# A change to a kernel

A Trainium2 kernel in raw Bass. Each change is traced through the code before it is run; then its result is given, and at the end why.

## The inputs

From the reference program:

~~~python
D_MODEL = 1024
BATCH = 1
SEQ = 512
DEPTH = 2
CHUNK = 64
N_MIXERS = 4
GROUP_W = D_MODEL // N_MIXERS
RET_HEADS = 4
RET_DIM = GROUP_W // RET_HEADS
SWA_Q_HEADS = 4
SWA_KV_HEADS = 2
SWA_DIM = GROUP_W // SWA_Q_HEADS
SWA_WINDOW = 128
SWA_PREV_CHUNKS = SWA_WINDOW // CHUNK - 1
MLA_HEADS = 4
MLA_NOPE = GROUP_W // MLA_HEADS
MLA_ROPE = MLA_NOPE // 2
MLA_V = GROUP_W // MLA_HEADS
MLA_Q_RANK = 3 * GROUP_W // 4
MLA_KV_RANK = GROUP_W // 2
QBLOCK = 128
S5_GROUP_CH = 16
S5_GROUPS = GROUP_W // S5_GROUP_CH
S5_STATE = 64
XA_HEADS = 4
XA_DIM = D_MODEL // XA_HEADS
MEM_TOKENS = 256
PEER_HEADS = 8
PEER_NKEYS = 128
PEER_EXPERTS = PEER_NKEYS * PEER_NKEYS
PEER_TOPK = 16
PEER_HALF = 128
PEER_BLOCK = 128
ROPE_THETA = 10000.0
EPS = 1e-6
NEG = -1e30
RET_COLS = 4 * RET_HEADS * RET_DIM
SWA_COLS = SWA_Q_HEADS * SWA_DIM + 2 * SWA_KV_HEADS * SWA_DIM
MLA_COLS = MLA_Q_RANK + MLA_KV_RANK + MLA_ROPE
S5_COLS = GROUP_W
N_IN = RET_COLS + SWA_COLS + MLA_COLS + S5_COLS
~~~

The reference program's inputs, by name, type and shape:

~~~text
x: float32 [1, 512, 1024]
mem: float32 [1, 256, 1024]
positions: int32 [1, 512]
g_mix: float32 [2, 1024]
w_in: float32 [2, 1024, 2144]
swa_sinks: float32 [2, 4]
swa_gq: float32 [2, 64]
swa_gk: float32 [2, 64]
mla_g_cq: float32 [2, 192]
mla_g_ckv: float32 [2, 128]
mla_w_uq: float32 [2, 192, 384]
mla_w_ukv: float32 [2, 128, 512]
mla_gq: float32 [2, 96]
mla_gk: float32 [2, 96]
s5_a_re: float32 [2, 16, 64]
s5_a_im: float32 [2, 16, 64]
s5_log_dt: float32 [2, 16]
s5_b_re: float32 [2, 16, 64, 16]
s5_b_im: float32 [2, 16, 64, 16]
s5_c_re: float32 [2, 16, 16, 64]
s5_c_im: float32 [2, 16, 16, 64]
s5_d: float32 [2, 256]
s5_w_glu: float32 [2, 256, 512]
g_out: float32 [2, 1024]
w_out: float32 [2, 1024, 1024]
g_xa: float32 [2, 1024]
g_mem: float32 [2, 1024]
xa_wq: float32 [2, 1024, 1024]
xa_wk: float32 [2, 1024, 1024]
xa_wv: float32 [2, 1024, 1024]
xa_wo: float32 [2, 1024, 1024]
xa_gq: float32 [2, 256]
xa_gk: float32 [2, 256]
g_ffn: float32 [2, 1024]
peer_wq: float32 [2, 1024, 2048]
peer_keys: float32 [2, 8, 2, 128, 128]
peer_u: float32 [2, 16384, 1024]
peer_v: float32 [2, 16384, 1024]
~~~

## The kernel

This version passes the check below. Parts that the changes do not touch are left out, as marked.

~~~python
import math
import numpy as np
import concourse.bass as bass
from concourse import mybir
from contextlib import ExitStack
F32 = mybir.dt.float32
I32 = mybir.dt.int32
U32 = mybir.dt.uint32
F32R = mybir.dt.float32r
ALU = mybir.AluOpType
ACT = mybir.ActivationFunctionType
AX = mybir.AxisListType
P = 128
DM = 1024
SEQ = 512
DEPTH = 2
CHUNK = 64
GW = 256
KT = DM // P
TT = SEQ // P
HD = 64
NH = 4
MEM = 256
MT = MEM // P
Q_RANK, KV_RANK, ROPE = 192, 128, 32
MD = HD + ROPE
XD = 256
PH, TOPK, NKEY = 8, 16, 128
EPS = 1e-6
# ... lines 30 to 39 left out
    def one(self):
        self.n += 1
        return 1
def bcast(ap, axis, n):
    v = ap.unsqueeze(axis)
    shape = list(v.shape)
    shape[axis] = n
    return v.to_broadcast(shape)
# ... lines 48 to 51 left out
    def at(self, name):
        v = self.i[name][bass.ds(self.layer, 1)]
        axes = " ".join("abcde"[:len(v.shape) - 1])
        rest = axes[2:]
        return v.rearrange(f"o {axes} -> (o a) {rest}") if rest else v.rearrange("o a -> (o a)")
# ... lines 57 to 83 left out
def rotate(e, done, tl, o1, o2, x1, x2, c, s, t1, t2):
# ... lines 85 to 87 left out
    e.tensor_tensor(o1, t1, t2, ALU.subtract).then_inc(done, tl.one())
    e.wait_ge(done, tl.n)
    e.tensor_tensor(t1, x1, s, ALU.mult).then_inc(done, tl.one())
    e.tensor_tensor(t2, x2, c, ALU.mult).then_inc(done, tl.one())
    e.wait_ge(done, tl.n)
# ... lines 93 to 114 stand in the diff
def transpose_job(e, dst, srcs, ident, pe_jobs):
    for k, s in enumerate(srcs):
        m = e.transpose(dst[0:s.shape[1], k * P:(k + 1) * P], s, ident)
    m.then_inc(pe_jobs, 1)
def matmul_job(e, dst, pairs, pe_jobs):
    for k, (lhsT, rhs) in enumerate(pairs):
        m = e.matmul(dst, lhsT, rhs, start=(k == 0), stop=(k == len(pairs) - 1))
    m.then_inc(pe_jobs, 1)
def high_part(e, n, k, dst, pe_jobs, highs):
    e.wait_ge(pe_jobs, n + 1)
    e.activation(dst, k.bank[n % 8][:, :].rearrange("p (k t) -> p k t", k=4), ACT.Copy).then_inc(highs, 1)
def low_part(e, n, k, high, dst, highs, count, freed):
    e.wait_ge(highs, count)
    e.tensor_tensor(dst, k.bank[n % 8][:, :].rearrange("p (k t) -> p k t", k=4), high.bitcast(F32), ALU.subtract).then_inc(freed, 1)
def quarter(a, t, half):
    return a[:, half * 4:half * 4 + 4, t * P:(t + 1) * P]
class Stream:
    RAW, SPLIT = 4, 4
    def __init__(self, k, name, ctx, sems, blocks):
        self.k, self.blocks = k, blocks
        self.raw = k.sb(name + "_raw", [P, self.RAW, 512], ctx=ctx)
        self.high = k.sb(name + "_high", [P, self.SPLIT, 512], F32R, ctx=ctx)
        self.low = k.sb(name + "_low", [P, self.SPLIT, 512], F32R, ctx=ctx)
        self.rounded, self.split, self.used = sems[0:3]
        self.loaded = sems[3:3 + self.RAW]
    def load(self, e):
        for i in range(KT * len(self.blocks)):
            rows, col, width, _, _ = self.blocks[i // KT]
# ... lines 143 to 151 stand in the diff
                _, _, _, first, jobs = self.blocks[old // KT]
                e.wait_ge(pe_jobs, first + jobs)
            elif old >= 0:
                e.wait_ge(self.used, old // KT * (KT - 1) + old % KT + 1)
            e.activation(self.high[:, i % self.SPLIT, 0:width], self.raw[:, i % self.RAW, 0:width], ACT.Copy).then_inc(self.rounded, 1)
    def low_block(self, e, b):
        width = self.blocks[b][2]
        for i in range(KT * b, KT * (b + 1)):
            e.wait_ge(self.rounded, i + 1)
            e.tensor_tensor(self.low[:, i % self.SPLIT, 0:width], self.raw[:, i % self.RAW, 0:width],
                            self.high[:, i % self.SPLIT, 0:width].bitcast(F32), ALU.subtract).then_inc(self.split, 1)
    def multiply(self, e, b, high, low, columns, owners, freed, pe_jobs):
        _, _, width, first, jobs = self.blocks[b]
        for j in range(jobs):
            bank_free(e, first + j, owners, freed)
        for q in range(KT):
            i = KT * b + q
            e.wait_ge(self.split, i + 1)
            for j in range(jobs):
                some = slice(j * P, (j + 1) * P)
                dst = self.k.bank[(first + j) % 8]
                for m, (ours, theirs) in enumerate(((self.high, high), (self.low, high), (self.high, low))):
                    w, a = ours[:, i % self.SPLIT, :], theirs[:, q, :]
                    if columns:
                        mm = e.matmul(dst[:, 0:a.shape[1]], w[:, some], a, start=(q == 0 and m == 0), stop=(q == KT - 1 and m == 2))
                    else:
                        mm = e.matmul(dst[:, 0:width], a[:, some], w[:, 0:width], start=(q == 0 and m == 0), stop=(q == KT - 1 and m == 2))
                if q == KT - 1:
                    mm.then_inc(pe_jobs, 1)
            if q < KT - 1:
                mm.then_inc(self.used, 1)
class Unit:
    def __init__(self, scores, nk, scale, mask, sink, values, width, out):
        self.scores, self.nk, self.scale, self.mask, self.sink = scores, nk, scale, mask, sink
        self.values, self.width, self.out = values, width, out
RING = 3
def attend_owners(units):
    owners = []
# ... lines 190 to 199 left out
def attend_tensor(e, k, units, base, owners, freed, pe_jobs, p_ring, pt_ring, p_ready):
    for s in range(len(units) + 2):
# ... lines 202 to 211 left out
        if s >= 2:
            u, n = units[s - 2], base + attend_job(units, s, 2)
            bank_free(e, n, owners, freed)
            turned = base + attend_job(units, s - 1, 1)
# ... lines 216 to 218 left out
def attend_vector(e, k, units, base, owners, done, tl, pe_jobs, vector_freed, s_ring, m, negm, sums, rsum, esink,
                  s_ready, p_ready, sink_ready):
    for s in range(len(units) + 2):
        if s < len(units):
# ... lines 223 to 227 left out
            src, dst = k.bank[n % 8][:, 0:w], s_ring[:, s % RING, 0:w]
# ... lines 229 to 252 left out
def attend_scalar(e, k, units, base, pe_jobs, scalar_freed, s_ring, p_ring, pt_ring, negm, sums, esink,
                  s_ready, p_ready, sink_ready):
    for s in range(len(units) + 1):
        if s < len(units):
# ... lines 257 to 263 left out
            e.activation(p_ring[:, s % RING, 0:w], s_ring[:, s % RING, 0:w], ACT.Exp, bias=negm[:, s:s + 1],
                         accum_out=sums[:, s:s + 1]).then_inc(p_ready, 1)
        if s >= 1:
# ... lines 267 to 271 left out
            e.activation(pt_ring[:, (s - 1) % RING, 0:w], k.bank[n % 8][:, 0:w], ACT.Copy).then_inc(scalar_freed, 1)
def projection(k, z, uT, s5):
    nc, i = k.nc, k.i
    squares_ready, to_root, rooted, rows_ready, pe_jobs, vector_freed, scalar_freed, g_loaded, \
        par_loaded, vec, dt_ready, exp_ready, adt_ready, angle_ready, sine_ready, unit_ready, pool, highs = k.sems[:18]
    owners = ["V"] * 8 + ["A"] * 18
    freed = {"V": vector_freed, "A": scalar_freed}
    blocks = Z_BLOCKS + [(Z_TOK, GW)]
    with ExitStack() as c:
        g = k.sb("g_mix", [P, DM], ctx=c)
        xn = k.sb("xn", [P, TT, DM], ctx=c)
        hh, hl = (k.sb(n, [P, KT, SEQ], F32R, ctx=c) for n in ("m_hh", "m_hl"))
        ss, ms, rs = (k.sb(n, [P, 8], ctx=c) for n in ("ss", "ms", "rs"))
        w_in = k.at("w_in").rearrange("(k p) n -> p k n", p=P)
        stream = Stream(k, "m_w", c, k.sems[18:25], [(w_in, col, n, 8 + 4 * b, 4 if b < 4 else 2) for b, (col, n) in enumerate(blocks)])
# ... lines 287 to 290 left out
        q1, q2 = (k.sb(n, [P, 8, SEQ // 2], ctx=c) for n in ("s5_q1", "s5_q2"))
        with nc.Block() as block:
            @block.sync
            def _(e):
                for name, dst in (("s5_are", are), ("s5_aim", aim), ("s5_ldt", dt)):
                    e.dma_start(dst[:, :], k.at(name)).then_inc(par_loaded, 16)
# ... lines 297 to 299 left out
            def _(e):
                e.wait_ge(par_loaded, 48)
                e.activation(dt[:, :], dt[:, :], ACT.Exp).then_inc(dt_ready, 1)
                e.wait_ge(adt_ready, 1)
                e.activation(s5.mag[:, :], adt[:, :], ACT.Exp).then_inc(exp_ready, 1)
                e.wait_ge(angle_ready, 1)
                e.activation(s5.sn[:, :], red[:, :], ACT.Sin).then_inc(sine_ready, 1)
# ... lines 307 to 316 stand in the diff
                    for t in range(TT if b < 4 else 2):
                        n = 8 + 4 * b + t
                        e.wait_ge(pe_jobs, n + 1)
                        dst = z[:, t, col:col + width] if b < 4 else uT[:, t, :]
                        e.activation(dst, k.bank[n % 8][:, 0:dst.shape[1]], ACT.Copy).then_inc(scalar_freed, 1)
            @block.vector
            def _(e):
# ... lines 324 to 331 left out
                e.sem_inc(angle_ready)
# ... lines 333 to 337 left out
                e.reciprocal(den[:, :], den[:, :]).then_inc(done, tl.one())
# ... lines 339 to 355 left out
                e.tensor_tensor(t1[:, :], t1[:, :], t2[:, :], ALU.subtract).then_inc(done, tl.one())
# ... lines 357 to 366 left out
            def _(e):
                tl = Tally()
                E = s5.E
# ... lines 370 to 377 left out
                while n < SEQ:
                    pr, pi = (bcast(pw[:, at + x, :], 2, n) for x in range(2))
                    a, b = q1[:, :, 0:n], q2[:, :, 0:n]
                    er, ei = E[:, 0, :, 0:n], E[:, 1, :, 0:n]
                    for dst, u, v, op in ((0, pr, pi, ALU.subtract), (1, pi, pr, ALU.add)):
                        e.tensor_tensor(a, er, u, ALU.mult).then_inc(pool, tl.one())
                        e.tensor_tensor(b, ei, v, ALU.mult).then_inc(pool, tl.one())
                        e.wait_ge(pool, tl.n)
                        e.tensor_tensor(E[:, dst, :, n:2 * n], a, b, op).then_inc(pool, tl.one())
                        e.wait_ge(pool, tl.n)
                    if 2 * n < SEQ:
# ... lines 389 to 394 left out
                        e.tensor_tensor(pw[:, nxt, :], a, b, ALU.subtract).then_inc(pool, tl.one())
# ... lines 396 to 403 left out
            def _(e):
                for n in range(8):
                    t, half = n // 2, n % 2
                    e.wait_ge(rows_ready, t + 1)
                    transpose_job(e, k.bank[n], [xn[:, t, (half * 4 + q) * P:(half * 4 + q + 1) * P] for q in range(4)],
                                  k.ident[:, :], pe_jobs)
                e.wait_ge(vector_freed, 8)
                for b in range(len(blocks)):
                    stream.multiply(e, b, hh, hl, b == 4, owners, freed, pe_jobs)
        k.section_ends()
# ... lines 414 to 420 stand in the diff
        cz = k.sb("s5_cz", [P, 2, 8, P], ctx=c)
# ... lines 422 to 428 stand in the diff
        with nc.Block() as block:
            @block.sync
            def _(e):
                e.dma_start(b[:, :, :, :], k.at("s5_b")).then_inc(b_loaded, 16)
# ... lines 433 to 436 left out
            def _(e):
                def input_of(j):
                    if j >= 3:
                        e.wait_ge(bu_read, j - 2)
                    for part in range(2):
                        e.matmul(k.bank[2 * (j % 3) + part][:, :], b[:, part, j, :], uT[:, j // 4, :],
                                 start=True, stop=True).then_inc(pe_jobs, 1)
                e.wait_ge(b_loaded, 16)
                input_of(0)
                input_of(1)
                e.wait_ge(c_ready, 1)
# ... lines 448 to 454 stand in the diff
                    m.then_inc(y_done, 1)
                e.wait_ge(gelu_ready, 2)
                e.wait_ge(o_loaded, 32)
                e.wait_ge(bu_read, 8)
                for t in range(TT):
# ... lines 460 to 486 stand in the diff
                    e.scalar_tensor_tensor(out=a1[:, :] if q else a2[:, :], in0=uT[:, q, :], scalar=d[:, q:q + 1],
                                           in1=k.bank[6 + q][:, :], op0=ALU.mult, op1=ALU.add).then_inc(d_ready, 1)
                for t in range(TT):
                    e.wait_ge(sig_ready, t + 1)
                    e.tensor_tensor(y[:, t, 3, :], k.bank[t][:, 0:GW], sig[:, t, :], ALU.mult).then_inc(done, tl.one())
            @block.gpsimd
            def _(e):
                tl = Tally()
                e.wait_ge(c_loaded, 16)
                zr, zi = bcast(s5.zr[:, :], 2, P), bcast(s5.zi[:, :], 2, P)
                cr, ci = cc[:, 0, :, :], cc[:, 1, :, :]
                e.tensor_tensor(q1[:, :, :], cr, zr, ALU.mult).then_inc(pool, tl.one())
                e.tensor_tensor(q2[:, :, :], ci, zi, ALU.mult).then_inc(pool, tl.one())
                e.wait_ge(pool, tl.n)
                e.tensor_tensor(cz[:, 0, :, :], q1[:, :, :], q2[:, :, :], ALU.subtract).then_inc(pool, tl.one())
                e.wait_ge(pool, tl.n)
# ... lines 503 to 532 stand in the diff
                for t in range(TT):
                    e.wait_ge(pe_jobs, 16 + t + 1)
                    e.activation(sig[:, t, :], k.bank[t][:, GW:2 * GW], ACT.Sigmoid).then_inc(sig_ready, 1)
        k.section_ends()
def retention(k, z, y):
    nc = k.nc
    m_loaded, pe_jobs, vec, rows_ready, vector_freed, scalar_freed, silu_ready, to_root, rooted = k.sems[:9]
    owners = ["A"] * 8 + ["V"] * 16 + ["A"] * 4
    freed = {"V": vector_freed, "A": scalar_freed}
    widths = [SEQ - P * j for j in range(TT)]
    starts = [sum(widths[:j]) for j in range(TT)]
    with ExitStack() as c:
# ... lines 545 to 551 left out
        mu, var, rs = (k.sb(n, [P, TT * NH], ctx=c) for n in ("r_mu", "r_var", "r_rs"))
        with nc.Block() as block:
# ... lines 554 to 557 left out
            def _(e):
# ... lines 559 to 566 left out
                e.sem_inc(rows_ready)
                e.wait_ge(m_loaded, 16)
                for n in range(8, 24):
                    h, j = (n - 8) // TT, (n - 8) % TT
                    e.wait_ge(pe_jobs, n + 1)
                    e.tensor_tensor(sm[:, h, starts[j]:starts[j] + widths[j]], k.bank[n % 8][:, 0:widths[j]],
                                    mask[:, h, 0:widths[j]], ALU.mult).then_inc(vector_freed, 1)
                e.wait_ge(scalar_freed, 12)
                e.tensor_reduce(mu[:, :], o[:, :, :], AX.X, ALU.add).then_inc(done, tl.one())
# ... lines 576 to 578 left out
                e.tensor_tensor(cen[:, :, :], o[:, :, :], bcast(mu[:, :], 2, HD), ALU.subtract).then_inc(done, tl.one())
# ... lines 580 to 582 left out
                e.tensor_reduce(var[:, :], sq[:, :, :], AX.X, ALU.add).then_inc(done, tl.one())
# ... lines 584 to 628 left out
def window_and_latent(k, z, y):
# ... lines 630 to 632 left out
    owners = ["V"] * 3 + ["A"] * 8 + ["A"] * 14
    freed = {"V": vector_freed, "A": scalar_freed}
    NW = 6
    with ExitStack() as c:
        def sb(name, shape, dt=F32):
            return k.sb("a_" + name, shape, dt, ctx=c)
        gw, gq, gk = sb("gw", [P, NW * HD]), sb("gq", [P, MD]), sb("gk", [P, MD])
# ... lines 640 to 650 left out
        st = sb("st", [P, 24])
# ... lines 652 to 675 left out
        owners = owners + attend_owners(units)
        with nc.Block() as block:
# ... lines 678 to 784 left out
            def _(e):
# ... lines 786 to 801 left out
                for n in range(17, 25):
                    e.wait_ge(pe_jobs, n + 1)
                    e.activation(mT[:, n - 17, :], k.bank[n % 8][0:MD, :], ACT.Copy).then_inc(scalar_freed, 1)
# ... lines 805 to 807 left out
            def _(e):
# ... lines 809 to 812 left out
                e.wait_ge(vector_freed, 3)
# ... lines 814 to 828 left out
                for n in range(17, 25):
                    bank_free(e, n, owners, freed)
                    h = n - 17
                    src = mq if h < NH else kf
# ... lines 833 to 836 left out
def mix_out(k, y):
    nc = k.nc
    g_loaded, squares_ready, to_root, rooted, rows_ready, pe_jobs, vector_freed, vec, highs = k.sems[:9]
    owners = ["V"] * 16
    freed = {"V": vector_freed}
    G = TT * 4
    with ExitStack() as c:
        g = k.sb("o_g", [P, DM], ctx=c)
        junk = k.sb("o_junk", [P, GW], ctx=c)
        hh, hl = (k.sb(n, [P, KT, SEQ], F32R, ctx=c) for n in ("o_hh", "o_hl"))
        yn = k.sb("o_yn", [P, G, GW], ctx=c)
        ss, ms, rs = (k.sb(n, [P, G], ctx=c) for n in ("o_ss", "o_ms", "o_rs"))
        w_out = k.at("w_out").rearrange("(k p) n -> p k n", p=P)
        stream = Stream(k, "o_w", c, k.sems[9:16], [(w_out, b * 512, 512, 8 + 4 * b, 4) for b in range(2)])
        yv = y[:, :, :, :].rearrange("p t m d -> p (t m) d")
        with nc.Block() as block:
            @block.sync
            def _(e):
                e.dma_start(g[:, :], k.at("g_out")).then_inc(g_loaded, 16)
# ... lines 856 to 871 stand in the diff
                    stream.low_block(e, b)
# ... lines 873 to 888 stand in the diff
                    b, t = (n - 8) // TT, (n - 8) % TT
                    e.wait_ge(pe_jobs, n + 1)
                    xs = k.x_sb[:, t, b * 512:(b + 1) * 512]
                    e.tensor_tensor(xs, xs, k.bank[n % 8][:, :], ALU.add).then_inc(vector_freed, 1)
            @block.tensor
            def _(e):
                for n in range(8):
                    t, half = n // 2, n % 2
                    e.wait_ge(rows_ready, 4 * t + 2 * half + 2)
                    transpose_job(e, k.bank[n], [yn[:, 4 * t + 2 * half + q // 2, (q % 2) * P:(q % 2 + 1) * P] for q in range(4)],
                                  k.ident[:, :], pe_jobs)
                e.wait_ge(vector_freed, 8)
                for b in range(2):
                    stream.multiply(e, b, hh, hl, False, owners, freed, pe_jobs)
        k.section_ends()
def cross_attention(k):
    nc = k.nc
    g_loaded, mem_loaded, squares_ready, to_root, rooted, rows_ready, pe_jobs, vector_freed, scalar_freed, vec, \
# ... lines 907 to 915 stand in the diff
        g, gm, gq, gk = sb("g", [P, DM]), sb("gm", [P, DM]), sb("gq", [P, 2]), sb("gk", [P, 2])
        mem = sb("mem", [P, MT, DM])
        xn = sb("xn", [P, tiles, DM])
        hh, hl = sb("hh", [P, KT, SEQ], F32R), sb("hl", [P, KT, SEQ], F32R)
        ss, ms, rs = sb("ss", [P, 8]), sb("ms", [P, 8]), sb("rs", [P, 8])
        mh, ml = sb("mh", [P, KT, MEM], F32R), sb("ml", [P, KT, MEM], F32R)
# ... lines 922 to 928 stand in the diff
        o_tok = q_tok
        units = [Unit([(qT[:, 2 * h + a, t * P:(t + 1) * P], kT[:, h, a, :]) for a in range(2)], MT, XD ** -0.5, None, None,
                      [v_tok[:, j, h * XD:(h + 1) * XD] for j in range(MT)], XD, o_tok[:, t, h * XD:(h + 1) * XD])
                 for t in range(TT) for h in range(NH)]
        base = len(owners)
# ... lines 934 to 950 stand in the diff
                for b in range(8):
                    stream.low_block(e, b)
# ... lines 953 to 973 stand in the diff
                    high_part(e, turn + n, k, quarter(hh, n // 2, n % 2), pe_jobs, highs)
                for b in (6, 7):
                    stream.round_block(e, b, pe_jobs)
            @block.vector
            def _(e):
# ... lines 979 to 1013 stand in the diff
                    low_part(e, turn + n, k, quarter(hh, n // 2, n % 2), quarter(hl, n // 2, n % 2), highs, n_norm + n + 1, vector_freed)
                for n in range(8):
                    b, t = n // TT, n % TT
                    at = turn + 8 + n
                    e.wait_ge(pe_jobs, at + 1)
                    xs = k.x_sb[:, t, b * 512:(b + 1) * 512]
                    e.tensor_tensor(xs, xs, k.bank[at % 8][:, :], ALU.add).then_inc(vector_freed, 1)
            @block.tensor
            def _(e):
                for n in range(n_norm):
                    t, half = n // 2, n % 2
                    bank_free(e, n, owners, freed)
# ... lines 1026 to 1044 stand in the diff
                    at = turn + n
                    bank_free(e, at, owners, freed)
                    last = base + attend_job(units, NH * t + NH - 1 + 2, 2)
                    e.wait_ge(vector_freed, owners[:last + 1].count("V"))
                    transpose_job(e, k.bank[at % 8], [o_tok[:, t, (half * 4 + q) * P:(half * 4 + q + 1) * P] for q in range(4)],
                                  k.ident[:, :], pe_jobs)
                e.wait_ge(vector_freed, owners[:turn + 8].count("V"))
# ... lines 1052 to 1054 left out
def peer_scores(k, hh_, hl_, scores):
    nc = k.nc
    g_loaded, k_loaded, squares_ready, to_root, rooted, rows_ready, pe_jobs, vector_freed, scalar_freed, vec, \
        highs, s_stored = k.sems[:12]
    owners = ["V"] * 8 + ["A"] * 32
    freed = {"V": vector_freed, "A": scalar_freed}
    HH = 2 * PH
    with ExitStack() as c:
        g = k.sb("p_g", [P, DM], ctx=c)
        s_all = k.sb("p_s", [P, TT, 2 * PH, NKEY], ctx=c)
        xn = k.sb("p_xn", [P, TT, DM], ctx=c)
        junk = k.sb("p_junk", [P, DM], ctx=c)
        ss, ms, rs = (k.sb(n, [P, 8], ctx=c) for n in ("p_ss", "p_ms", "p_rs"))
        wq = k.at("peer_wq").rearrange("(k p) n -> p k n", p=P)
        stream = Stream(k, "p_w", c, k.sems[12:19], [(wq, b * 512, 512, 8 + 4 * b, 4) for b in range(4)])
        keys = k.sb("p_keys", [P, HH, NKEY], ctx=c)
        qT = k.sb("p_qT", [P, HH, SEQ], ctx=c)
        src = [k.x_sb[:, t, :] for t in range(TT)]
        with nc.Block() as block:
            @block.sync
            def _(e):
                e.dma_start(g[:, :], k.at("g_ffn")).then_inc(g_loaded, 16)
                stream.load(e)
                e.dma_start(keys[:, :, :], k.at("peer_keys")).then_inc(k_loaded, 16)
                for t in range(TT):
                    e.wait_ge(scalar_freed, 16 + 4 * (t + 1))
                    e.dma_start(scores[t], s_all[:, t, :, :]).then_inc(s_stored, 16)
                e.wait_ge(s_stored, 16 * TT)
# ... lines 1083 to 1091 stand in the diff
                    e.wait_ge(pe_jobs, n + 1)
                    if n < 24:
                        e.activation(qT[:, n - 8, :], k.bank[n % 8][:, :], ACT.Copy).then_inc(scalar_freed, 1)
                    else:
                        t, four = (n - 24) // 4, (n - 24) % 4
                        e.activation(s_all[:, t, 4 * four:4 * four + 4, :],
                                     k.bank[n % 8][:, :].rearrange("p (h n) -> p h n", h=4), ACT.Copy).then_inc(scalar_freed, 1)
# ... lines 1099 to 1110 left out
            def _(e):
                for n in range(8):
                    t, half = n // 2, n % 2
                    e.wait_ge(rows_ready, t + 1)
                    transpose_job(e, k.bank[n], [xn[:, t, (half * 4 + q) * P:(half * 4 + q + 1) * P] for q in range(4)],
                                  k.ident[:, :], pe_jobs)
                e.wait_ge(vector_freed, 8)
# ... lines 1118 to 1120 left out
                for n in range(24, 40):
# ... lines 1122 to 1124 left out
                    for q in range(4):
                        hh = 4 * four + q
# ... lines 1127 to 1130 left out
def peer_route(k, hh_, hl_, scores, gates, acts):
    nc = k.nc
    HH = 2 * PH
    KK = PH * TOPK
    SET = 4
# ... lines 1136 to 1142 left out
    PIECES = 8
# ... lines 1144 to 1148 left out
        def sb(name, shape, dt=F32):
            return k.sb("t_" + name, shape, dt, ctx=c)
# ... lines 1151 to 1401 left out
        def sb(name, shape, dt=F32):
            return k.sb("e_" + name, shape, dt, ctx=c)
# ... lines 1404 to 1408 left out
        tiles = [(t, half) for t in range(TT) for half in range(2)]
# ... lines 1410 to 1494 left out
def trunk(nc, i, out, scratch, debug=None):
    outer = ExitStack()
    with outer:
        k = Shared(nc, i)
        def sb(name, shape, dt=F32, ctx=outer):
            return ctx.enter_context(nc.sbuf_tensor(name, shape, dt))
        k.sb = sb
        k.bank = [outer.enter_context(nc.psum_tensor(f"bank{n}", [P, 512], F32)) for n in range(8)]
        k.sems = [outer.enter_context(nc.semaphore(f"s{n}")) for n in range(26)]
        k.all_sems = range(k.sems[0].num, k.sems[-1].num + 1)
        k.x_sb = sb("x_sb", [P, TT, DM])
        k.ident = sb("ident", [P, P])
# ... lines 1507 to 1610 left out
    for part, (bp, cp) in enumerate(((a["s5_b_re"], a["s5_c_re"]), (a["s5_b_im"], a["s5_c_im"]))):
# ... lines 1612 to 1641 left out
~~~

## The check

Each version is built for the chip and then run in the instruction-level simulator with its race detector on. The run must end, and the outputs must be finite and agree with the reference within bounds. A version can fail by a data race, a semaphore race, a deadlock, NaN or inf, wrong values, a read of memory that it has not written, or a refusal by the build. The simulator fills memory that was never written with NaN and refuses most reads of bytes that still belong to an earlier tile.

## Change 1, to the kernel above

~~~diff
--- before.py
+++ after.py
@@ -93,22 +93,26 @@
     e.tensor_tensor(o2, t1, t2, ALU.add).then_inc(done, tl.one())
     e.wait_ge(done, tl.n)
 def norm_scalar(e, tiles, junk, ss, ms, squares_ready, to_root, rooted):
-    for t, src in enumerate(tiles):
+    for t in range(len(tiles) + 1):
+        if t < len(tiles):
+            if t:
+                e.wait_ge(squares_ready, t)
+            e.activation(junk, tiles[t], ACT.Square, accum_out=ss[:, t:t + 1]).then_inc(squares_ready, 1)
         if t:
-            e.wait_ge(squares_ready, t)
-        e.activation(junk, src, ACT.Square, accum_out=ss[:, t:t + 1]).then_inc(squares_ready, 1)
-    e.wait_ge(to_root, 1)
-    e.activation(ms[:, 0:len(tiles)], ms[:, 0:len(tiles)], ACT.Sqrt).then_inc(rooted, 1)
+            e.wait_ge(to_root, t)
+            e.activation(ms[:, t - 1:t], ms[:, t - 1:t], ACT.Sqrt).then_inc(rooted, 1)
 def norm_vector(e, done, tl, tiles, gains, xn, ss, ms, rs, squares_ready, to_root, rooted, rows_ready):
-    n = len(tiles)
-    e.wait_ge(squares_ready, n)
-    e.tensor_scalar(ms[:, 0:n], ss[:, 0:n], 1.0 / DM, EPS, ALU.mult, ALU.add).then_inc(to_root, 1)
-    e.wait_ge(rooted, 1)
-    e.reciprocal(rs[:, 0:n], ms[:, 0:n]).then_inc(done, tl.one())
-    e.wait_ge(done, tl.n)
-    for t, src in enumerate(tiles):
-        e.scalar_tensor_tensor(out=xn[:, t, :], in0=src, scalar=rs[:, t:t + 1], in1=gains[t], op0=ALU.mult, op1=ALU.mult)\
-         .then_inc(rows_ready, 1)
+    for t in range(len(tiles) + 1):
+        if t < len(tiles):
+            e.wait_ge(squares_ready, t + 1)
+            e.tensor_scalar(ms[:, t:t + 1], ss[:, t:t + 1], 1.0 / DM, EPS, ALU.mult, ALU.add).then_inc(to_root, 1)
+        if t:
+            at = slice(t - 1, t)
+            e.wait_ge(rooted, t)
+            e.reciprocal(rs[:, at], ms[:, at]).then_inc(done, tl.one())
+            e.wait_ge(done, tl.n)
+            e.scalar_tensor_tensor(out=xn[:, t - 1, :], in0=tiles[t - 1], scalar=rs[:, at], in1=gains[t - 1],
+                                   op0=ALU.mult, op1=ALU.mult).then_inc(rows_ready, 1)
 def bank_free(e, n, owners, freed):
     if n >= 8:
         e.wait_ge(freed[owners[n - 8]], owners[:n - 7].count(owners[n - 8]))
@@ -143,9 +147,11 @@
             if i >= self.RAW:
                 e.wait_ge(self.split, i - self.RAW + 1)
             e.dma_start(self.raw[:, i % self.RAW, 0:width], rows[:, i % KT, col:col + width]).then_inc(self.loaded[i % self.RAW], 16)
-    def round_block(self, e, b, pe_jobs):
+    def round_first(self, e, pe_jobs):
+        self.round_block(e, 0, pe_jobs, 0, self.SPLIT)
+    def round_block(self, e, b, pe_jobs, lo=0, hi=KT):
         width = self.blocks[b][2]
-        for i in range(KT * b, KT * (b + 1)):
+        for i in range(KT * b + lo, KT * b + hi):
             e.wait_ge(self.loaded[i % self.RAW], 16 * (i // self.RAW + 1))
             old = i - self.SPLIT
             if old >= 0 and old % KT == KT - 1:
@@ -307,10 +313,11 @@
                 e.activation(s5.cs[:, :], cred[:, :], ACT.Sin).then_inc(sine_ready, 1)
                 norm_scalar(e, [k.x_sb[:, t, :] for t in range(TT)], q1[:, 0:4, :].rearrange("p a b -> p (a b)"),
                             ss, ms, squares_ready, to_root, rooted)
+                stream.round_first(e, pe_jobs)
                 e.sem_inc(unit_ready)
                 for n in range(8):
                     high_part(e, n, k, quarter(hh, n // 2, n % 2), pe_jobs, highs)
-                stream.round_block(e, 0, pe_jobs)
+                stream.round_block(e, 0, pe_jobs, stream.SPLIT)
                 for b, (col, width) in enumerate(blocks):
                     if b + 1 < len(blocks):
                         stream.round_block(e, b + 1, pe_jobs)
@@ -414,7 +421,7 @@
 def s5_scan(k, uT, y, s5):
     nc = k.nc
     b_loaded, c_loaded, o_loaded, pe_jobs, vec, w_done, h_ready, bu_read, pool, c_ready, d_ready, gelu_ready, \
-        sig_ready, y_done, g_done = k.sems[:15]
+        sig_ready, y_done, g_done, cz_summed = k.sems[:16]
     with ExitStack() as c:
         b = k.sb("s5_b", [P, 2, 8, P], ctx=c)
         cc = k.sb("s5_c", [P, 2, 8, P], ctx=c)
@@ -422,7 +429,8 @@
         q1, q2 = (k.sb(n, [P, 8, P], ctx=c) for n in ("s5_cq1", "s5_cq2"))
         d = k.sb("s5_d", [P, 2], ctx=c)
         wg = k.sb("s5_wg", [P, 2, 512], ctx=c)
-        a1, a2, p1, p2 = (k.sb(n, [P, SEQ], ctx=c) for n in ("s5_a1", "s5_a2", "s5_p1", "s5_p2"))
+        a1, a2, a3, a4 = (k.sb(n, [P, SEQ], ctx=c) for n in ("s5_a1", "s5_a2", "s5_a3", "s5_a4"))
+        pr = k.sb("s5_p", [P, 2, 4, SEQ], ctx=c)
         wr, gr, hr = (k.sb(n, [P, 2, 2, SEQ], ctx=c) for n in ("s5_w", "s5_g", "s5_h"))
         yg = k.sb("s5_yg", [P, 2, SEQ], ctx=c)
         sig = k.sb("s5_sig", [P, TT, GW], ctx=c)
@@ -448,7 +456,7 @@
                 for j in range(8):
                     if j + 2 < 8:
                         input_of(j + 2)
-                    e.wait_ge(h_ready, j + 1)
+                    e.wait_ge(h_ready, 2 * j + 2)
                     for part in range(2):
                         m = e.matmul(k.bank[6 + j // 4][:, :], cz[:, part, j, :], hr[:, j % 2, part, :],
                                      start=(j % 4 == 0 and part == 0), stop=(j % 4 == 3 and part == 1))
@@ -460,27 +468,37 @@
                     matmul_job(e, k.bank[t][:, :], [(yg[:, q, t * P:(t + 1) * P], wg[:, q, :]) for q in range(2)], pe_jobs)
             @block.vector
             def _(e):
+                LAG = 1
                 tl = Tally()
                 done = vec
+                def sums_of(j):
+                    e.wait_ge(g_done, 4 * j + 4)
+                    if j >= 2:
+                        e.wait_ge(y_done, j - 1)
+                    for part, op in enumerate((ALU.subtract, ALU.add)):
+                        e.tensor_tensor(hr[:, j % 2, part, :], pr[:, j % 2, 2 * part, :], pr[:, j % 2, 2 * part + 1, :], op)\
+                         .then_inc(h_ready, 1)
                 for j in range(8):
                     e.wait_ge(pe_jobs, 2 * j + 2)
                     br, bi = (k.bank[2 * (j % 3) + part][:, :] for part in range(2))
                     er, ei = s5.E[:, 0, j, :], s5.E[:, 1, j, :]
-                    e.tensor_tensor(a1[:, :], br, er, ALU.mult).then_inc(done, tl.one())
-                    e.tensor_tensor(a2[:, :], bi, ei, ALU.mult).then_inc(done, tl.one())
+                    for out, a, b in ((a1, br, er), (a2, bi, ei), (a3, bi, er), (a4, br, ei)):
+                        m = e.tensor_tensor(out[:, :], a, b, ALU.mult)
+                        m.then_inc(done, tl.one())
                     e.wait_ge(done, tl.n)
                     e.tensor_tensor(wr[:, j % 2, 0, :], a1[:, :], a2[:, :], ALU.add).then_inc(done, tl.one())
+                    e.tensor_tensor(wr[:, j % 2, 1, :], a3[:, :], a4[:, :], ALU.subtract).then_inc(bu_read, 1)
                     e.wait_ge(done, tl.n)
-                    e.tensor_tensor(a1[:, :], bi, er, ALU.mult).then_inc(done, tl.one())
-                    e.tensor_tensor(a2[:, :], br, ei, ALU.mult).then_inc(done, tl.one())
-                    e.wait_ge(done, tl.n)
-                    e.tensor_tensor(wr[:, j % 2, 1, :], a1[:, :], a2[:, :], ALU.subtract).then_inc(bu_read, 1)
                     e.wait_ge(bu_read, j + 1)
                     if j >= 2:
-                        e.wait_ge(g_done, j - 1)
+                        e.wait_ge(g_done, 4 * (j - 1))
                     for part in range(2):
                         e.tensor_tensor_scan(gr[:, j % 2, part, :], s5.mag[:, j:j + 1].to_broadcast([P, SEQ]),
                                              wr[:, j % 2, part, :], 0.0, ALU.mult, ALU.add).then_inc(w_done, 1)
+                    if j >= LAG:
+                        sums_of(j - LAG)
+                for j in range(8 - LAG, 8):
+                    sums_of(j)
                 e.wait_ge(o_loaded, 32)
                 for q in range(2):
                     e.wait_ge(y_done, 4 * q + 4)
@@ -503,30 +521,19 @@
                 e.tensor_tensor(q1[:, :, :], cr, zi, ALU.mult).then_inc(pool, tl.one())
                 e.tensor_tensor(q2[:, :, :], ci, zr, ALU.mult).then_inc(pool, tl.one())
                 e.wait_ge(pool, tl.n)
-                e.tensor_tensor(q1[:, :, :], q1[:, :, :], q2[:, :, :], ALU.add).then_inc(pool, tl.one())
-                e.wait_ge(pool, tl.n)
-                e.tensor_scalar(cz[:, 1, :, :], q1[:, :, :], -1.0, None, ALU.mult).then_inc(pool, tl.one())
-                e.wait_ge(pool, tl.n)
-                e.sem_inc(c_ready)
+                e.tensor_tensor(q1[:, :, :], q1[:, :, :], q2[:, :, :], ALU.add).then_inc(cz_summed, 1)
                 for j in range(8):
                     er, ei = s5.E[:, 0, j, :], s5.E[:, 1, j, :]
                     g_re, g_im = gr[:, j % 2, 0, :], gr[:, j % 2, 1, :]
                     e.wait_ge(w_done, 2 * j + 2)
                     if j >= 2:
-                        e.wait_ge(y_done, j - 1)
-                    e.tensor_tensor(p1[:, :], g_re, er, ALU.mult).then_inc(pool, tl.one())
-                    e.tensor_tensor(p2[:, :], g_im, ei, ALU.mult).then_inc(pool, tl.one())
-                    e.wait_ge(pool, tl.n)
-                    e.tensor_tensor(hr[:, j % 2, 0, :], p1[:, :], p2[:, :], ALU.subtract).then_inc(pool, tl.one())
-                    e.wait_ge(pool, tl.n)
-                    e.tensor_tensor(p1[:, :], g_re, ei, ALU.mult).then_inc(pool, tl.one())
-                    e.tensor_tensor(p2[:, :], g_im, er, ALU.mult).then_inc(pool, tl.one())
-                    e.wait_ge(pool, tl.n)
-                    e.sem_inc(g_done)
-                    e.tensor_tensor(hr[:, j % 2, 1, :], p1[:, :], p2[:, :], ALU.add).then_inc(h_ready, 1)
-                    e.wait_ge(h_ready, j + 1)
+                        e.wait_ge(h_ready, 2 * (j - 1))
+                    for n, (a, b) in enumerate(((g_re, er), (g_im, ei), (g_re, ei), (g_im, er))):
+                        e.tensor_tensor(pr[:, j % 2, n, :], a, b, ALU.mult).then_inc(g_done, 1)
             @block.scalar
             def _(e):
+                e.wait_ge(cz_summed, 1)
+                e.activation(cz[:, 1, :, :], q1[:, :, :], ACT.Copy, scale=-1.0).then_inc(c_ready, 1)
                 for q in range(2):
                     e.wait_ge(d_ready, q + 1)
                     e.activation(yg[:, q, :], a1[:, :] if q else a2[:, :], ACT.Gelu_apprx_tanh).then_inc(gelu_ready, 1)
@@ -856,16 +863,21 @@
                 stream.load(e)
             @block.scalar
             def _(e):
-                for n in range(G):
-                    if n:
-                        e.wait_ge(squares_ready, n)
-                    e.activation(junk[:, :], yv[:, n, :], ACT.Square, accum_out=ss[:, n:n + 1]).then_inc(squares_ready, 1)
-                e.wait_ge(to_root, 1)
-                e.activation(ms[:, :], ms[:, :], ACT.Sqrt).then_inc(rooted, 1)
+                for t in range(TT + 1):
+                    if t < TT:
+                        for n in range(4 * t, 4 * t + 4):
+                            if n:
+                                e.wait_ge(squares_ready, n)
+                            e.activation(junk[:, :], yv[:, n, :], ACT.Square, accum_out=ss[:, n:n + 1]).then_inc(squares_ready, 1)
+                    if t:
+                        at = slice(4 * t - 4, 4 * t)
+                        e.wait_ge(to_root, t)
+                        e.activation(ms[:, at], ms[:, at], ACT.Sqrt).then_inc(rooted, 1)
+                stream.round_first(e, pe_jobs)
                 for n in range(8):
                     high_part(e, n, k, quarter(hh, n // 2, n % 2), pe_jobs, highs)
-                for b in range(2):
-                    stream.round_block(e, b, pe_jobs)
+                stream.round_block(e, 0, pe_jobs, stream.SPLIT)
+                stream.round_block(e, 1, pe_jobs)
             @block.gpsimd
             def _(e):
                 for b in range(2):
@@ -873,16 +885,21 @@
             @block.vector
             def _(e):
                 tl = Tally()
-                e.wait_ge(squares_ready, G)
-                e.tensor_scalar(ms[:, :], ss[:, :], 1.0 / GW, EPS, ALU.mult, ALU.add).then_inc(to_root, 1)
-                e.wait_ge(rooted, 1)
-                e.reciprocal(rs[:, :], ms[:, :]).then_inc(vec, tl.one())
-                e.wait_ge(vec, tl.n)
                 e.wait_ge(g_loaded, 16)
-                for n in range(G):
-                    m = n % 4
-                    e.scalar_tensor_tensor(out=yn[:, n, :], in0=yv[:, n, :], scalar=rs[:, n:n + 1], in1=g[:, m * GW:(m + 1) * GW],
-                                           op0=ALU.mult, op1=ALU.mult).then_inc(rows_ready, 1)
+                for t in range(TT + 1):
+                    if t < TT:
+                        at = slice(4 * t, 4 * t + 4)
+                        e.wait_ge(squares_ready, 4 * t + 4)
+                        e.tensor_scalar(ms[:, at], ss[:, at], 1.0 / GW, EPS, ALU.mult, ALU.add).then_inc(to_root, 1)
+                    if t:
+                        at = slice(4 * t - 4, 4 * t)
+                        e.wait_ge(rooted, t)
+                        e.reciprocal(rs[:, at], ms[:, at]).then_inc(vec, tl.one())
+                        e.wait_ge(vec, tl.n)
+                        for m in range(4):
+                            n = 4 * (t - 1) + m
+                            e.scalar_tensor_tensor(out=yn[:, n, :], in0=yv[:, n, :], scalar=rs[:, n:n + 1], in1=g[:, m * GW:(m + 1) * GW],
+                                                   op0=ALU.mult, op1=ALU.mult).then_inc(rows_ready, 1)
                 for n in range(8):
                     low_part(e, n, k, quarter(hh, n // 2, n % 2), quarter(hl, n // 2, n % 2), highs, n + 1, vector_freed)
                 for n in range(8, 16):
@@ -907,9 +924,13 @@
         s_ready, p_ready, sink_ready, q_root, q_rooted, heads_ready, highs = k.sems[:17]
     tiles = MT + TT
     n_norm = 2 * tiles
-    owners = ["V"] * n_norm + ["A"] * (4 + 4 + 8) + ["V"] * (4 + 8)
+    owners = ["V"] * n_norm + ["A"] * (2 * TT + 2 * MT) + ["V"] * 8 + ["A"] * (2 * MT) + ["V"] * NH
     freed = {"V": vector_freed, "A": scalar_freed}
-    proj, heads = n_norm, n_norm + 16
+    q_first = n_norm
+    k_first = q_first + 2 * TT
+    q_heads = k_first + 2 * MT
+    v_first = q_heads + 8
+    k_heads = v_first + 2 * MT
     with ExitStack() as c:
         def sb(name, shape, dt=F32):
             return k.sb("x_" + name, shape, dt, ctx=c)
@@ -922,7 +943,7 @@
         q_tok = sb("q", [P, TT, DM])
         k_tok, v_tok = sb("k", [P, MT, DM]), sb("v", [P, MT, DM])
         kT = sb("kT", [P, NH, 2, MEM])
-        qT = xn[:, MT:tiles, :].rearrange("p t (a n) -> p (t a) n", a=2)
+        qT = xn[:, 0:TT, :].rearrange("p t (a n) -> p (t a) n", a=2)
         st, qr = sb("st", [P, 24]), sb("qr", [P, 24])
         s_ring, p_ring, pt_ring = (sb(n, [P, RING, MEM]) for n in ("sr", "pr", "ptr"))
         m, negm, sums, rsum, esink = (sb(n, [P, 16]) for n in ("m", "negm", "sums", "rsum", "esink"))
@@ -934,17 +955,20 @@
         owners = owners + attend_owners(units)
         turn = len(owners)
         owners = owners + ["V"] * 16
-        src = [mem[:, t, :] for t in range(MT)] + [k.x_sb[:, t, :] for t in range(TT)]
-        firsts = [proj, proj + 2, proj + 4, proj + 6, proj + 8, proj + 12, turn + 8, turn + 12]
+        src = [k.x_sb[:, t, :] for t in range(TT)] + [mem[:, t, :] for t in range(MT)]
+        gains = [g[:, :]] * TT + [gm[:, :]] * MT
+        turned = [quarter(hh, t, half) for t in range(TT) for half in range(2)] + [quarter(mh, t, half) for t in range(MT) for half in range(2)]
+        turned_low = [quarter(hl, t, half) for t in range(TT) for half in range(2)] + [quarter(ml, t, half) for t in range(MT) for half in range(2)]
+        firsts = [q_first, q_first + TT, k_first, k_first + MT, v_first, v_first + MT, turn + 8, turn + 12]
         stream = Stream(k, "x_w", c, k.sems[17:24],
-                        [(k.at(("xa_wk", "xa_wv", "xa_wq", "xa_wo")[b // 2]).rearrange("(k p) n -> p k n", p=P), b % 2 * 512, 512,
-                          firsts[b], MT if b < 4 else TT) for b in range(8)])
+                        [(k.at(("xa_wq", "xa_wk", "xa_wv", "xa_wo")[b // 2]).rearrange("(k p) n -> p k n", p=P), b % 2 * 512, 512,
+                          firsts[b], MT if 2 <= b < 6 else TT) for b in range(8)])
         with nc.Block() as block:
             @block.sync
             def _(e):
-                e.dma_start(mem[:, :, :], k.i["mem"][0].rearrange("(t p) d -> p t d", p=P)).then_inc(mem_loaded, 16)
                 for name, dst in (("g_xa", g), ("g_mem", gm), ("xa_gq", gq), ("xa_gk", gk)):
                     e.dma_start(dst[:, :], k.at(name)).then_inc(g_loaded, 16)
+                e.dma_start(mem[:, :, :], k.i["mem"][0].rearrange("(t p) d -> p t d", p=P)).then_inc(mem_loaded, 16)
                 stream.load(e)
             @block.gpsimd
             def _(e):
@@ -953,21 +977,26 @@
             @block.scalar
             def _(e):
                 e.wait_ge(mem_loaded, 16)
-                norm_scalar(e, src, q_tok[:, 0, :], ss, ms, squares_ready, to_root, rooted)
+                norm_scalar(e, src, v_tok[:, 0, :], ss, ms, squares_ready, to_root, rooted)
+                stream.round_first(e, pe_jobs)
                 for n in range(n_norm):
-                    t, half = n // 2, n % 2
-                    high_part(e, n, k, quarter(mh, t, half) if t < MT else quarter(hh, t - MT, half), pe_jobs, highs)
-                stream.round_block(e, 0, pe_jobs)
+                    high_part(e, n, k, turned[n], pe_jobs, highs)
+                stream.round_block(e, 0, pe_jobs, stream.SPLIT)
                 for b in range(6):
+                    if b == 4:
+                        stream.round_block(e, b, pe_jobs, stream.SPLIT)
+                        e.wait_ge(q_root, 2)
+                        e.activation(st[:, 16:24], st[:, 16:24], ACT.Sqrt).then_inc(q_rooted, 1)
                     if b < 5:
-                        stream.round_block(e, b + 1, pe_jobs)
-                    for t in range(MT if b < 4 else TT):
+                        stream.round_block(e, b + 1, pe_jobs, 0, stream.SPLIT if b == 3 else KT)
+                    for t in range(MT if b >= 2 else TT):
                         n = firsts[b] + t
                         e.wait_ge(pe_jobs, n + 1)
-                        dst = (k_tok, v_tok, q_tok)[b // 2][:, t, (b % 2) * 512:(b % 2 + 1) * 512]
+                        dst = (q_tok, k_tok, v_tok)[b // 2][:, t, (b % 2) * 512:(b % 2 + 1) * 512]
                         e.activation(dst, k.bank[n % 8][:, :], ACT.Copy).then_inc(scalar_freed, 1)
-                e.wait_ge(q_root, 1)
-                e.activation(st[:, :], st[:, :], ACT.Sqrt).then_inc(q_rooted, 1)
+                    if b == 2:
+                        e.wait_ge(q_root, 1)
+                        e.activation(st[:, 0:16], st[:, 0:16], ACT.Sqrt).then_inc(q_rooted, 1)
                 attend_scalar(e, k, units, base, pe_jobs, scalar_freed, s_ring, p_ring, pt_ring, negm, sums, esink,
                               s_ready, p_ready, sink_ready)
                 for n in range(8):
@@ -979,35 +1008,41 @@
                 tl = Tally()
                 done = vec
                 e.wait_ge(g_loaded, 64)
-                norm_vector(e, done, tl, src, [gm[:, :]] * MT + [g[:, :]] * TT, xn, ss, ms, rs, squares_ready, to_root, rooted, rows_ready)
+                norm_vector(e, done, tl, src, gains, xn, ss, ms, rs, squares_ready, to_root, rooted, rows_ready)
                 for n in range(n_norm):
-                    t, half = n // 2, n % 2
-                    (h, l), tt = ((mh, ml), t) if t < MT else ((hh, hl), t - MT)
-                    low_part(e, n, k, quarter(h, tt, half), quarter(l, tt, half), highs, n + 1, vector_freed)
-                e.wait_ge(scalar_freed, 4)
-                for n, (tok, t) in enumerate([(k_tok, t) for t in range(MT)] + [(q_tok, t) for t in range(TT)]):
-                    if n == MT:
-                        e.wait_ge(scalar_freed, 16)
+                    low_part(e, n, k, turned[n], turned_low[n], highs, n + 1, vector_freed)
+                def head_squares(tok, tiles, at):
+                    for t in range(tiles):
+                        e.wait_ge(done, tl.n)
+                        e.tensor_tensor(xn[:, TT, :], tok[:, t, :], tok[:, t, :], ALU.mult).then_inc(done, tl.one())
+                        e.wait_ge(done, tl.n)
+                        e.tensor_reduce(st[:, at + NH * t:at + NH * (t + 1)], xn[:, TT, :].rearrange("p (h d) -> p h d", h=NH),
+                                        AX.X, ALU.add).then_inc(done, tl.one())
                     e.wait_ge(done, tl.n)
-                    e.tensor_tensor(xn[:, 0, :], tok[:, t, :], tok[:, t, :], ALU.mult).then_inc(done, tl.one())
+                    some = slice(at, at + NH * tiles)
+                    e.tensor_scalar(st[:, some], st[:, some], 1.0 / XD, EPS, ALU.mult, ALU.add).then_inc(q_root, 1)
+                def head_norm(tok, tiles, at, count):
+                    some = slice(at, at + NH * tiles)
+                    e.wait_ge(q_rooted, count)
+                    e.reciprocal(qr[:, some], st[:, some]).then_inc(done, tl.one())
                     e.wait_ge(done, tl.n)
-                    e.tensor_reduce(st[:, 4 * n:4 * n + 4], xn[:, 0, :].rearrange("p (h d) -> p h d", h=NH), AX.X, ALU.add).then_inc(done, tl.one())
-                e.wait_ge(done, tl.n)
-                e.tensor_scalar(st[:, :], st[:, :], 1.0 / XD, EPS, ALU.mult, ALU.add).then_inc(q_root, 1)
-                e.wait_ge(q_rooted, 1)
-                e.reciprocal(qr[:, :], st[:, :]).then_inc(done, tl.one())
-                e.wait_ge(done, tl.n)
-                for n, (tok, t) in enumerate([(k_tok, t) for t in range(MT)] + [(q_tok, t) for t in range(TT)]):
-                    v = tok[:, t, :].rearrange("p (h d) -> p h d", h=NH)
-                    e.tensor_tensor(v, v, bcast(qr[:, 4 * n:4 * n + 4], 2, XD), ALU.mult).then_inc(heads_ready, 1)
-                for n in range(12):
-                    e.wait_ge(pe_jobs, heads + n + 1)
-                    src_bank = k.bank[(heads + n) % 8]
-                    if n < 4:
-                        e.tensor_tensor(kT[:, n, :, :], src_bank[:, :].rearrange("p (a n) -> p a n", a=2), bcast(gk[:, :], 2, MEM),
-                                        ALU.mult).then_inc(vector_freed, 1)
-                    else:
-                        e.tensor_scalar(qT[:, n - 4, :], src_bank[:, :], gq[:, n % 2:n % 2 + 1], None, ALU.mult).then_inc(vector_freed, 1)
+                    for t in range(tiles):
+                        v = tok[:, t, :].rearrange("p (h d) -> p h d", h=NH)
+                        e.tensor_tensor(v, v, bcast(qr[:, at + NH * t:at + NH * (t + 1)], 2, XD), ALU.mult).then_inc(heads_ready, 1)
+                e.wait_ge(scalar_freed, 2 * TT)
+                head_squares(q_tok, TT, 0)
+                head_norm(q_tok, TT, 0, 1)
+                e.wait_ge(scalar_freed, 2 * TT + 2 * MT)
+                head_squares(k_tok, MT, NH * TT)
+                for n in range(8):
+                    e.wait_ge(pe_jobs, q_heads + n + 1)
+                    e.tensor_scalar(qT[:, n, :], k.bank[(q_heads + n) % 8][:, :], gq[:, n % 2:n % 2 + 1], None, ALU.mult)\
+                     .then_inc(vector_freed, 1)
+                head_norm(k_tok, MT, NH * TT, 2)
+                for n in range(NH):
+                    e.wait_ge(pe_jobs, k_heads + n + 1)
+                    e.tensor_tensor(kT[:, n, :, :], k.bank[(k_heads + n) % 8][:, :].rearrange("p (a n) -> p a n", a=2),
+                                    bcast(gk[:, :], 2, MEM), ALU.mult).then_inc(vector_freed, 1)
                 attend_vector(e, k, units, base, owners, done, tl, pe_jobs, vector_freed, s_ring, m, negm, sums, rsum,
                               esink, s_ready, p_ready, sink_ready)
                 for n in range(8):
@@ -1026,19 +1061,23 @@
                     e.wait_ge(rows_ready, t + 1)
                     transpose_job(e, k.bank[n % 8], [xn[:, t, (half * 4 + q) * P:(half * 4 + q + 1) * P] for q in range(4)],
                                   k.ident[:, :], pe_jobs)
+                e.wait_ge(vector_freed, n_norm)
                 for b in range(6):
-                    e.wait_ge(vector_freed, 2 * MT if b < 4 else n_norm)
-                    stream.multiply(e, b, mh if b < 4 else hh, ml if b < 4 else hl, False, owners, freed, pe_jobs)
-                for n in range(12):
-                    at = heads + n
-                    bank_free(e, at, owners, freed)
-                    e.wait_ge(heads_ready, MT if n < 4 else MT + TT)
-                    if n < 4:
-                        srcs = [k_tok[:, t, n * XD + a * P:n * XD + (a + 1) * P] for a in range(2) for t in range(MT)]
-                    else:
-                        srcs = [q_tok[:, t, (n - 4) * P:(n - 3) * P] for t in range(TT)]
-                    transpose_job(e, k.bank[at % 8], srcs, k.ident[:, :], pe_jobs)
-                e.wait_ge(vector_freed, n_norm + 12)
+                    h, l = (hh, hl) if b < 2 else (mh, ml)
+                    stream.multiply(e, b, h, l, False, owners, freed, pe_jobs)
+                    if b == 3:
+                        e.wait_ge(heads_ready, TT)
+                        for n in range(8):
+                            bank_free(e, q_heads + n, owners, freed)
+                            transpose_job(e, k.bank[(q_heads + n) % 8], [q_tok[:, t, n * P:(n + 1) * P] for t in range(TT)],
+                                          k.ident[:, :], pe_jobs)
+                e.wait_ge(heads_ready, TT + MT)
+                for n in range(NH):
+                    bank_free(e, k_heads + n, owners, freed)
+                    transpose_job(e, k.bank[(k_heads + n) % 8],
+                                  [k_tok[:, t, n * XD + a * P:n * XD + (a + 1) * P] for a in range(2) for t in range(MT)],
+                                  k.ident[:, :], pe_jobs)
+                e.wait_ge(vector_freed, n_norm + 8 + NH)
                 attend_tensor(e, k, units, base, owners, freed, pe_jobs, p_ring, pt_ring, p_ready)
                 for n in range(8):
                     t, half = n // 2, n % 2
@@ -1083,9 +1122,10 @@
             @block.scalar
             def _(e):
                 norm_scalar(e, src, junk[:, :], ss, ms, squares_ready, to_root, rooted)
+                stream.round_first(e, pe_jobs)
                 for n in range(8):
                     high_part(e, n, k, quarter(hh_, n // 2, n % 2), pe_jobs, highs)
-                stream.round_block(e, 0, pe_jobs)
+                stream.round_block(e, 0, pe_jobs, stream.SPLIT)
                 for n in range(8, 40):
                     if n < 20 and n % 4 == 0:
                         stream.round_block(e, (n - 8) // 4 + 1, pe_jobs)
~~~

### Trace

1. Hunks in order:
   - `norm_scalar`/`norm_vector`: run per tile, with columns of `ss`, `ms`, `rs`; `squares_ready`, `to_root`, `rooted` count up to the tile count.
   - `Stream`: `round_first` (i = 0..3) and bounds on `round_block`.
   - projection, mix_out, peer_scores: `round_first` before the high parts. mix_out's norm also goes per t, in columns of four.
   - s5_scan: `cz_summed` (sems[15]), `a3`, `a4`, `pr`; gpsimd's loop over j does only products, vector does the sums into `hr`, and ScalarE negates `cz[:, 1]`.
   - cross_attention: x tiles precede mem tiles, blocks go q, k, v, o, bank jobs are renumbered, and the head norms are split into q and k.

2. `norm_scalar`, four tiles. Scalar runs Square 0; at t=1 it waits `squares_ready` 1, runs Square 1, then waits `to_root` 1 and runs Sqrt on column 0. Vector at t=0 waits `squares_ready` 1 and writes ms[0] (`to_root` 1). At t=1 it waits `squares_ready` 2, writes ms[1], then waits `rooted` 1. Does a cycle form? Scalar issues Square t before its wait on `to_root` t, and that increment needs Square t-1 and, from t=3, `rooted` t-2, whose Sqrt scalar issued in its trip t-2. Last trip t=4: scalar waits `to_root` 4, vector waits `rooted` 4. No cycle. `e.wait_ge(done, tl.n)` stands between the reciprocal and its use as a scalar operand, the same-engine read after write that the Trainium skill's VectorE page warns about.

3. In projection the junk is `q1`, which gpsimd also uses. Can gpsimd start while a Square writes it? `e.sem_inc(unit_ready)` still follows the last `wait_ge(to_root, 4)`, which implies that Square 3 completed. `round_first` now delays `unit_ready`; it waits only on `loaded` for i = 0..3, whose loads wait on nothing (`if i >= self.RAW`), and `old` is negative. No cycle with vector's `split`.

4. The rest of block 0, i = 4..7, waits `used` 1..4. It comes after the high parts, so tensor can reach `multiply`, where items 0..3 are already rounded. mix_out's `round_block(1)` at i=11 has old=7 and waits pe_jobs 12, block 0's end. Both close. mix_out's norm: t=1 squares 4..7, then Sqrt of columns 0:4 after `to_root` 1; `rows_ready` still reaches 16 in n order, as tensor's `4 * t + 2 * half + 2` expects.

5. s5_scan, `cz`. Gpsimd writes cz[0], waits `pool`, then builds q1 and increments `cz_summed`. Scalar waits for 1, writes cz[1] = Copy(-1·q1) and increments `c_ready`. Does tensor's `wait_ge(c_ready, 1)` still cover cz[0]? Yes, since cz[0]'s wait precedes the q1 work in gpsimd's program. ScalarE computes func(scale·in+bias), so Copy with an immediate scale of -1 negates. Scalar's wait stands first in its program, so nothing blocks it.

6. Vector at j=0: four products read banks 0 and 1 (one PSUM input each) into a1..a4, wait `done`, then wr[0,0] and wr[0,1]; the latter increments `bu_read`. All four PSUM reads finished before `bu_read`, so input_of(3), which waits `bu_read` 1, may rewrite banks 0 and 1. At j=1, a1..a4 are rewritten: wr[0,0] was waited by `done` and wr[0,1] by `bu_read`. The loop names `a`, `b`, `out` are local to that function; tensor's `b` is still the outer buffer.

7. Rings at j=3. Scan writes gr[1] after g_done 8, i.e. all products of j=0 and 1 have read. Is g_done ordered? Each Q7 core works in order and completion needs all eight, so counts rise in program order. Gpsimd j=3 writes pr[1] after h_ready 4, i.e. both sums of j=1. `sums_of(3)` writes hr[1] after y_done 2, i.e. tensor finished j=1. Tensor j=3 waits h_ready 8 = both sums of 3. wr[1] rewritten at j=3: scan 1 completed, because sums_of(1) in trip 2 waited g_done 8, which follows w_done 4.

8. Deadlock in that pipeline? Vector trip j needs pe_jobs 2j+2 from input_of(j), issued in tensor's trip j-2 after its trip j-3, which needs sums_of(j-3), done in vector trip j-2. sums_of(j-1) in trip j needs gpsimd j-1, which needs w_done 2j and h_ready 2(j-2), both earlier; its y_done j-2 needs tensor trip j-3. Last: sums_of(7) after the loop gives h_ready 16. Afterwards a2 and a1 are reused with all readers done. No cycle.

9. Space in s5_scan: pr is 2·4·512·4 = 16384 bytes. b, cc, cz, q1+q2 come to 32768, wg 4096, a's 8192, wr/gr/hr 24576, yg and sig 8192, pr 16384, d 8: 94216. Of the buffers allocated outside s5_scan, x_sb, ident and E are about 49 KiB; z, y and uT are not printed but by the input widths near 50 KiB. The estimate of about 190 KiB is under the skill's 208; unseen buffers cannot be added.

10. Cross-attention numbering: n_norm=12, q_first=12, k_first=20, q_heads=24..31, v_first=32, k_heads=36..39, base=40. Tensor issues transposes 0..11, b0 (12..15), b1 (16..19), b2 (20, 21), b3 (22, 23), q heads, b4 (32, 33), b5 (34, 35), k heads. The order equals the numbers, so pe_jobs thresholds hold. Owners: V12, A12, V8, A4, V4. Scalar evacuates b0..b5 as 4,4,2,2,2,2; vector does 12, 8, 4. Both agree, and the final wait n_norm+8+NH = 24 is met.

11. Scalar against tensor around b=3. Scalar b=2: round block 3 (i=27 has old=23, waits pe_jobs 22), evacuate, wait q_root 1. Vector's q_root 1 needs scalar_freed 8, given in b=0 and 1. Scalar b=3: round i=32..35, old 31 waits pe_jobs 24 = block 3's end, whose banks were freed by scalar counts 3 and 4; then evacuate 22 and 23, count 12. Tensor's q heads need heads_ready 4 and A counts up to 12: available. Scalar b=4: i=36..39 wait `used` 29..32 from block 4's q=0..3, which needs V counts 13 and 14, i.e. vector's q-head evacuations.

12. Is vector stuck before those? It waits scalar_freed 12, squares k, increments q_root to 2, then evacuates q heads, with no further scalar dependency. Scalar then passes q_root 2, sets q_rooted 2, and rounds block 5; old 40..43 need V counts 15 and 16, also given. Vector's `head_norm(k_tok, ..., 2)` follows. Tensor's k heads need heads_ready 6 and V 17..20. All are met.

13. Memory reuse. qT is now xn tiles 0..3, written after pe_jobs 25 and up, long after those tiles were transposed. Scratch xn[:, 4] is first rewritten after scalar_freed 8, after transposes 8 and 9. st[0:16] is rooted by scalar while vector may write st[16:24]: disjoint. Junk v_tok tile 0 is overwritten only in b4, by the same engine, after waits. `turned` sends 0..7 to hh and 8..11 to mh, matching `src` and the weight blocks; jobs `MT if 2 <= b < 6` match firsts.

14. `mem` is read by vector only after `squares_ready`, behind scalar's mem_loaded. `gains` pairs g with x and gm with mem. wq is loaded first and used with hh. Values stay the same.

15. Weighing: no fault was found. The riskiest new access is the `pr`/`hr` handoff between gpsimd, vector and tensor, closed by `e.wait_ge(h_ready, 2 * (j - 1))`, `g_done, 4 * j + 4` and `y_done, j - 1`; next is block 4's split rounding, closed by step 11. What remains is unseen space and left-out lines. The forecast is a pass.

Verdict before the run: it passes the check (chance of passing: 88 in 100).

### Result

The version passed the check.

## Why change 1 passed

A near version deadlocked:

~~~text
DeadlockException: Deadlock detected!
simulate(): machine quiescent with 34 timeline(s) still parked — deadlock:
  core 0 I-4272: parked on SemWait { wait: SyncWait { sync_type: semaphore, id: 118, ant_name: Some("s18"), wait_mode: sem_ge_imm, wait_value: Some(37), wait_reg: None }, receive_overhead_ns: 0 }
  core 0 I-4394: parked on SemWait { wait: SyncWait { sync_type: semaphore, id: 117, ant_name: Some("s17"), wait_mode: sem_ge_imm, wait_value: Some(37), wait_reg: None }, receive_overhead_ns: 35 }
[cut]
~~~

From that version to this one:

~~~diff
--- before.py
+++ after.py
@@ -984,9 +984,10 @@
                 stream.round_block(e, 0, pe_jobs, stream.SPLIT)
                 for b in range(6):
-                    if b < 5:
-                        stream.round_block(e, b + 1, pe_jobs)
                     if b == 4:
+                        stream.round_block(e, b, pe_jobs, stream.SPLIT)
                         e.wait_ge(q_root, 2)
                         e.activation(st[:, 16:24], st[:, 16:24], ACT.Sqrt).then_inc(q_rooted, 1)
+                    if b < 5:
+                        stream.round_block(e, b + 1, pe_jobs, 0, stream.SPLIT if b == 3 else KT)
                     for t in range(MT if b >= 2 else TT):
                         n = firsts[b] + t
~~~

It could most easily have broken in cross-attention, where ScalarE both rounds weights and empties the banks that the q-head transposes reuse. At b = 3 it now rounds only i = 32..35, through `0, stream.SPLIT if b == 3 else KT`, then evacuates jobs 22 and 23, taking `scalar_freed` to 12. The other half, i = 36..39, waits until b = 4.

The near version rounded all of block 4 at b = 3, before those evacuations. By the code, item 36 (old = 32) waits `used` 29, the end of q = 0 in block 4's multiply. TensorE runs the q heads first, and `bank_free` for job 30 needs `scalar_freed` 11, which only evacuating job 22 gives: a closed cycle.

The message fits. s17 is `rounded` and s18 is `split`. The wait for s17 ≥ 37 is likely gpsimd's `low_block` at item 36; the wait for s18 ≥ 37 is likely the load of item 40, since TensorE cannot have reached item 36. The cut lines hide ScalarE's and TensorE's waits, so the pair is not named.

The deciding rule comes from the code: an engine must not wait for a job queued behind its own later increment.

On a chip. No chip run of this version is shown, and a pass in the simulator leaves that open.

The trace in hindsight. The forecast was right. Step 11 decided it: it traced the split rounding, the q heads' need for A counts up to 12, and `used` 29..32. It did not say that rounding all of block 4 at b = 3 would close the cycle. Two claims in step 13 are false. One is "Junk v_tok tile 0 is overwritten only in b4"; b = 5 also writes that tile, columns 512 to 1023, behind the same `to_root` waits, which follow the last Square, so nothing breaks. The other is that vector may write st[16:24] while scalar roots st[0:16]; vector's `head_norm(q_tok, TT, 0, 1)` waits `q_rooted` 1 before `head_squares(k_tok, ...)`, so the two cannot overlap, and this is harmless too. Step 9 guessed the unprinted buffers; the accepted build settles that space doubt. Step 3 rested partly on left-out gpsimd lines.

To carry over. When a prefetch through a small ring is moved ahead of bank evacuations on the same engine, check whether its ring-slot wait needs a multiply queued behind work that needs those evacuations.
